# A change to a kernel

A Trainium2 kernel in Tile. Each change is traced through the code before it is run; then its result is given, and at the end why.

## The inputs

From the reference program:

~~~python
D_MODEL = 1024
BATCH = 1
SEQ = 256
DEPTH = 2
HEAD_DIM = 64
EPS = 1e-6
S5_WIDTH = 256
S5_GROUP = 16
S5_GROUPS = S5_WIDTH // S5_GROUP
S5_STATE = 64
CONV_WIDTH = D_MODEL - S5_WIDTH
CONV_HEADS = CONV_WIDTH // HEAD_DIM
CONV_K = 3
IN_EVEN = S5_WIDTH + 3 * CONV_WIDTH
MOBA_HEADS = 4
NSA_HEADS = 12
NSA_KV_HEADS = 2
NSA_GROUP = NSA_HEADS // NSA_KV_HEADS
MOBA_W = MOBA_HEADS * HEAD_DIM
NSA_W = NSA_HEADS * HEAD_DIM
KV_W = NSA_KV_HEADS * HEAD_DIM
IN_ODD = 3 * MOBA_W + NSA_W + 6 * KV_W + 3 * NSA_HEADS
MOBA_BLOCK = 256
MOBA_TOPK = 3
CMP_BLOCK = 32
CMP_STRIDE = 16
CMP_HIDDEN = 256
SEL_BLOCK = 64
SEL_TOPK = 8
WINDOW = 512
Q_BLOCK = 64
FORCED_SCORE = 1e4
N_GROUPS = 4
EXPERTS_PER_GROUP = 4
N_EXPERTS = N_GROUPS * EXPERTS_PER_GROUP
EXPERT_TOPK = 2
EXPERT_FF = 256
kernel_name = 'hybrid_s5_conv_moba_nsa_hmoe'
~~~

The reference program's inputs, by name, type and shape:

~~~text
x: float32 [1, 256, 1024]
ev_norm_mix: float32 [1, 1024]
ev_w_in: float32 [1, 1024, 2560]
ev_w_out: float32 [1, 1024, 1024]
s5_lam_re: float32 [1, 16, 64]
s5_lam_im: float32 [1, 16, 64]
s5_log_dt: float32 [1, 16]
s5_b_re: float32 [1, 16, 64, 16]
s5_b_im: float32 [1, 16, 64, 16]
s5_c_re: float32 [1, 16, 16, 64]
s5_c_im: float32 [1, 16, 16, 64]
s5_d: float32 [1, 256]
s5_w_glu: float32 [1, 256, 256]
conv_w: float32 [1, 3, 768]
conv_b: float32 [1, 768]
od_norm_mix: float32 [1, 1024]
od_w_in: float32 [1, 1024, 2340]
od_w_out: float32 [1, 1024, 1024]
moba_q_norm: float32 [1, 64]
moba_k_norm: float32 [1, 64]
nsa_q_norm: float32 [1, 64]
nsa_kcmp_norm: float32 [1, 64]
nsa_ksel_norm: float32 [1, 64]
nsa_kwin_norm: float32 [1, 64]
cmp_pe_k: float32 [1, 32, 64]
cmp_w1_k: float32 [1, 2048, 256]
cmp_w2_k: float32 [1, 256, 64]
cmp_pe_v: float32 [1, 32, 64]
cmp_w1_v: float32 [1, 2048, 256]
cmp_w2_v: float32 [1, 256, 64]
moe_norm: float32 [2, 1024]
moe_w_group: float32 [2, 1024, 4]
moe_b_group: float32 [2, 4]
moe_w_expert: float32 [2, 1024, 16]
moe_b_expert: float32 [2, 16]
moe_w_gate: float32 [2, 16, 1024, 256]
moe_w_up: float32 [2, 16, 1024, 256]
moe_w_down: float32 [2, 16, 256, 1024]
~~~

## The kernel

This version passes the check below. Parts that the changes do not touch are left out, as marked.

~~~python
import math
from contextlib import ExitStack
import concourse.bass as bass
import concourse.tile as tile
from concourse import mybir
from concourse._compat import with_exitstack
F32 = mybir.dt.float32
F32R = mybir.dt.float32r
BF = mybir.dt.bfloat16
I32 = mybir.dt.int32
AF = mybir.ActivationFunctionType
OP = mybir.AluOpType
AX = mybir.AxisListType
EPS = 1e-6
RND = 12582912.0
LOG2E = 1.4426950408889634
LN2H, LN2L = 0.693359375, -2.12194440e-4
EXPC = (1 / 720, 1 / 120, 1 / 24, 1 / 6, 0.5, 1.0, 1.0)
NEG = -1e30
P = 128
_CST = {}
_SML = {}
_S5 = {}
def _table(d, items):
    o = 0
    for n, w in items:
        d[n] = (o, w)
        o += w
    return o
NCST = _table(_CST, [("tri", 128), ("iota", 64), ("cmask", 128), ("m01", 32), ("blk", 128), ("rep", 192), ("bm", 6),
                     ("least", 16), ("sel", 20)])
NSM0 = 8 * 3 + 12 + 32 + 128
NSML = _table(_SML, [("ldt", 8), ("lr", 8), ("li", 8), ("trig", 12), ("gcol", 32), ("ident", 128),
# ... lines 34 to 36 left out
EV_SPLIT = 'vvvvvvvvvvvvvvvvvvvv'
EV_STEPS = '0000000001111111111221111000'
EV_CONV = 'vvvvvv'
OD_SPLIT = 'vvvvvvvvvvvvvvppvvpppvvppppppppppppp'
OD_ORDER = 'T0 S3 C1 M3 E2 Q V-1 D'
EV_OUT_POOL = ()
OD_OUT_POOL = (1, 3, 5, 9, 11, 13)
OD_WAIT = {1: 3, 3: 3, 4: 2, 5: 3, 6: 1, 7: 3}
FIX = 6
OD_SLABS = [(0, 512), (512, 292), (804, 512), (1316, 512), (1828, 512)]
@with_exitstack
def tile_trunk(ctx: ExitStack, tc: tile.TileContext, x, cst, sml, s5c, ev_w_in, ev_w_out, od_w_in, od_w_out,
# ... lines 49 to 51 left out
    cpool = ctx.enter_context(tc.tile_pool(name="consts", bufs=1))
    ring = ctx.enter_context(tc.tile_pool(name="ring", bufs=10))
    big = ctx.enter_context(tc.tile_pool(name="big", bufs=1))
    psum = ctx.enter_context(tc.tile_pool(name="psum", bufs=2, space=bass.MemoryType.PSUM))
    def ps(tag, shape, dt=F32):
        return psum.tile(shape, dt, name=tag, tag=tag, bufs={"acc": 3, "mm": 2, "tp": 2, "o": 1}[tag])
    ctx.enter_context(tc.manual_schedule())
    h = big.tile([P, 2, 1024], F32, name="h")
    S = cpool.tile([P, NSML], F32, name="sml")
    C = cpool.tile([P, NCST], F32, name="cst")
    sy.dma_start(S[:, :NSM0], sml[:, :NSM0])
    def load_x(f):
        v = slice(f * 512, (f + 1) * 512)
        sy.dma_start(h[:, :, v], x[:, v].rearrange("(t p) n -> p t n", p=P))
    load_x(0)
    def cs(n):
        o, w = _CST[n]
        return C[:, o:o + w]
    def sm(n):
        o, w = _SML[n]
        return S[:, o:o + w]
    ident = sm("ident")
    zero = cpool.tile([P, P], BF, name="zero")
    ve.memset(zero, 0.0)
    spare = cpool.tile([P, 1], F32, name="spare")
    ve.memset(spare, 1.0)
    gcol = sm("gcol").rearrange("p (i c) -> p i c", i=4)
    def slab():
        return ring.tile([P, 2048], F32, name="slab")
    def load_ev(i, parts=1):
        out = []
        for k in range(2):
            s = slab().rearrange("p (i n) -> p i n", i=2)
            n = 2 // parts
            for m in range(parts):
                o = 4 * i + 2 * k + m * n
                sy.dma_start(s[:, m * n:(m + 1) * n], ev_w_in[o:o + n].rearrange("i p n -> p i n"))
                if o == 0:
                    load_x(1)
            out += [s[:, m].rearrange("p (c n) -> p c n", c=8) for m in range(2)]
        return out
    def load_od(i):
        off, n = OD_SLABS[i]
        out = []
        for k in range(2):
            s = slab()[:, :4 * n]
            sy.dma_start(s, bass.AP(tensor=od_w_in.tensor, offset=od_w_in.offset + off * 1024 + k * 4 * n,
                                    ap=[[8 * n, P], [1, 4 * n]]))
            out.append(s.rearrange("p (c n) -> p c n", c=4))
        return out
    def load_out(src):
        out = []
        for k in range(4):
            s = slab().rearrange("p (c n) -> p c n", c=2)
            sy.dma_start(s, src[k * 2 * P:(k + 1) * 2 * P, :].rearrange("(c p) n -> p c n", p=P))
            out += [s[:, 0], s[:, 1]]
        return out
    def expert(w, l, e):
        return w[l, e] if isinstance(e, int) else w[l, bass.ds(e, 1)].rearrange("o a b -> (o a) b")
    def load_expert(l, e, s=None):
        return [load_half(l, e, m, slab() if s is None else s[m]) for m in range(2)]
    def load_half(l, e, m, s):
        v = s.rearrange("p (k c n) -> p k c n", k=2, c=4)
        for k, w in enumerate((w_gate, w_up)):
            sy.dma_start(v[:, k], expert(w, l, e).rearrange("(p c) f -> p c f", c=8)[:, 4 * m:4 * m + 4])
        return v
    def load_down(l, es):
        out = []
        for e in es:
            s = slab().rearrange("p (c n) -> p c n", c=2)
            sy.dma_start(s, expert(w_down, l, e).rearrange("(p c) d -> p c d", c=2))
            out.append(s)
        return out
    MAGIC = float(0x5F3759DF)
    half = [slice(0, 64), slice(64, 128)]
    def rsq2(pool, y, v, shape, eng=None):
        e = eng or ve
        t = [pool.tile(list(shape), F32, name=f"rsq{i}_{len(shape)}_{shape[-1]}", bufs=2) for i in range(2)]
        e.tensor_scalar(y.bitcast(I32), v.bitcast(I32), -0.5, MAGIC, op0=OP.mult, op1=OP.add)
        e.tensor_scalar(t[0], v, -0.5, None, op0=OP.mult)
        for _ in range(3):
            e.tensor_tensor(t[1], y, y, op=OP.mult)
            e.tensor_tensor(t[1], t[1], t[0], op=OP.mult)
            if eng:
                e.tensor_scalar(t[1], t[1], 1.5, None, op0=OP.add)
                e.tensor_tensor(y, t[1], y, op=OP.mult)
            else:
                e.scalar_tensor_tensor(y, t[1], 1.5, y, op0=OP.add, op1=OP.mult)
    def sumsq(ss, t):
        junk = big.tile([P, 1024], BF, name="junk")
        ac.activation(junk, h[:, t], AF.Square, accum_out=ss[:, t:t + 1])
    def rstd(ss, eng=None):
        rs = big.tile([P, 2], F32, name="rs", bufs=2)
        (eng or ve).tensor_scalar(ss, ss, 1.0 / 1024, EPS, op0=OP.mult, op1=OP.add)
        rsq2(big, rs, ss, (P, 2), eng)
        return rs
    def root_rstd(ss, rs):
        e = [big.tile([P, 2], F32, name=f"rt{i}", bufs=2) for i in range(2)]
        ve.scalar_tensor_tensor(ss[:, 0], ss[:, 1], 1.0 / 1024, ss[:, 0], op0=OP.mult, op1=OP.add)
        ac.activation(e[0], ss[:, 0], AF.Sqrt)
        yield
        ve.reciprocal(rs, e[0])
        ve.tensor_tensor(e[1], rs, rs, op=OP.mult)
        ve.scalar_tensor_tensor(e[1], e[1], -0.5, ss[:, 0], op0=OP.mult, op1=OP.mult)
        ve.scalar_tensor_tensor(rs, e[1], 1.5, rs, op0=OP.add, op1=OP.mult)
    def new_ss():
        return big.tile([P, 2], F32, name="ss", bufs=2)
    def split(hi, lo, src, eng=None):
        ac.activation(hi, src, AF.Copy)
        (eng or ve).tensor_tensor(lo, src, hi.bitcast(F32), op=OP.subtract)
    def copy(i, o, s):
        if i % 2:
            ac.activation(o, s, AF.Copy)
        else:
            ve.tensor_copy(o, s)
    def col(v, c):
        return v[:, c * P:(c + 1) * P]
    def h_T(i):
        xh = big.tile([P, 8, 256], F32R, name="xh")
        xl = big.tile([P, 8, 256], F32R, name="xl")
# ... lines 172 to 188 left out
    def warm(n):
        p = ps("tp", [P, 512])
        for _ in range(n):
            pe.matmul(p.rearrange("p (a n) -> p a n", a=4), zero, zero[:, None, :].to_broadcast([P, 4, P]), start=True,
                      stop=True)
    def late_consts():
        nonlocal identb, trib, cmaskb, onesb, wr
        identb = cpool.tile([P, P], BF, name="identb")
        po.tensor_copy(identb, ident)
        trib = cpool.tile([P, P], BF, name="trib")
        po.tensor_copy(trib, cs("tri"))
        cmaskb = cpool.tile([P, P], BF, name="cmaskb")
        po.tensor_copy(cmaskb, cs("cmask"))
        onesb = cpool.tile([P, P], BF, name="onesb")
# ... lines 203 to 209 left out
    def even():
        with tc.tile_pool(name="even", bufs=1, reuse_waits="tile") as sp:
            order = [("u", 0), ("u", 1)] + [(k, j) for j in range(6) for k in ("xc", "gc", "gb")]
            W, slabs = {}, {}
            def weights(i):
                if i < 20:
                    wh = sp.tile([P, 8, P], F32R, name="w", bufs=6)
                    wl = sp.tile([P, 8, P], F32R, name="w", bufs=6)
                    W[i] = [wh, wl]
                    if i:
                        parts(i, 0, 8)
            def parts(i, a, b):
                wh, wl = W[i][:2]
                split(wh[:, a:b], wl[:, a:b], slabs[i // 4][i % 4][:, a:b], po if EV_SPLIT[i] == 'p' else ve)
# ... lines 224 to 238 left out
            def mm(i, c0, c1):
                if c0 == 0:
                    W[i].append(ps("mm" if i > 1 else "acc", [P, 256]))
                wh, wl, p = W[i]
                for n, (a, b) in enumerate(((wh, xh), (wh, xl), (wl, xh))):
                    for c in range(c0, c1):
                        pe.matmul(p, a[:, c], b[:, c], start=(c == 0 and n == 0), stop=(c == 7 and n == 2))
                return p
# ... lines 247 to 260 left out
            rB = sp.tile([P, 2, 256], F32, name="rB")
            yh = big.tile([P, 8, 256], F32R, name="yh")
            yl = big.tile([P, 8, 256], F32R, name="yl")
            uT = sp.tile([P, 2, 256], F32, name="uT")
            z = sp.tile([P, 258], F32, name="z")
# ... lines 266 to 271 left out
            for i, (k, j) in enumerate(order):
# ... lines 273 to 288 left out
                elif k == "xc":
                    st["xc"] = sp.tile([P, 256], F32, name="xc")
                    tt(st["xc"], p, rB[:, 1], op=OP.mult)
                elif k == "gc":
                    tt(z[:, 2:], p, st["xc"], op=OP.mult)
                    cv = sp.tile([P, 256], F32, name="cv")
# ... lines 295 to 300 left out
                else:
                    y = sp.tile([P, 256], F32, name="yb", tag="xc")
                    tt(y, p, st["cv"], op=OP.mult)
                    split(yh[:, 2 + j], yl[:, 2 + j], y)
                if i == 17:
                    dense = Dense(lambda: sp.tile([P, 1024], F32R, name="w", bufs=6), 1024,
# ... lines 307 to 315 left out
    class Dense:
        def __init__(s, alloc, n, units, yh, yl, pool):
            s.alloc, s.n, s.units, s.yh, s.yl, s.pool, s.W, s.done = alloc, n, units, yh, yl, pool, {}, 0
        def weights(s, k):
            while s.done < min(k, len(s.units)):
                _, v, o = s.units[s.done]
                wh, wl = s.alloc(), s.alloc()
                ac.activation(wh, v[:, o:o + s.n], AF.Copy)
                (po if s.done in s.pool else ve).tensor_tensor(wl, v[:, o:o + s.n], wh.bitcast(F32), op=OP.subtract)
                s.W[s.done] = wh, wl
                s.done += 1
        def mm(s, i, t, acc, first, last, fs=None):
            c = s.units[i][0]
            wh, wl = s.W[i]
            for m, (a, b) in enumerate(((s.yh, wh), (s.yl, wh), (s.yh, wl))):
                for f in fs or range(s.n // 512):
                    pe.matmul(acc[t, f], a[:, c, t * P:(t + 1) * P], b[:, f * 512:(f + 1) * 512],
                              start=(first and m == 0), stop=(last and m == 2))
# ... lines 334 to 350 left out
        def add(s, t, f, acc):
            o = s.units[-1][2] if s.n == 512 else f * 512
            v = h[:, t, o:o + 512]
            ve.tensor_tensor(v, v, acc[t, f], op=OP.add)
            if not t or o < 512:
                half_sum(t, o // 512)
            if not t and o:
                x_in["xh"] = big.tile([P, 2, 8, P], F32R, name="xhm", tag="xh")
                first_part(0)
    class S5:
        def __init__(s, sp):
            s.sp = sp
        def first(s):
            sp = s.sp
            s.T = T = lambda n, shape=(P, 8), dt=F32: sp.tile(list(shape), dt, name=n)
# ... lines 366 to 412 left out
        def load(s):
            s.cw = s.sp.tile([P, NS5], F32, name="s5c")
            sy.dma_start(s.cw, s5c)
            s.glu = s.cw[:, _S5["glu"][0]:][:, :_S5["glu"][1]]
        def prep(s):
            T = s.T
# ... lines 419 to 426 left out
            W = T("s5W", (P, 4, 8))
# ... lines 428 to 473 left out
            def cmul(o, a, b):
                tt(y1, a, b2(b[:, 0]), op=OP.mult)
                tt(y2, a, b2(b[:, 1]), op=OP.mult)
                tt(o[:, 0], y1[:, 0], y2[:, 1], op=OP.subtract)
                tt(o[:, 1], y1[:, 1], y2[:, 0], op=OP.add)
# ... lines 479 to 487 left out
            w12 = s.sp.tile([P, 2, 4, 8, 16], F32, name="s5w", tag="s5X")
# ... lines 489 to 501 left out
            E = T("s5E", (P, 2, 8, 64))
# ... lines 503 to 531 left out
            s.Oc = Oc = s.sp.tile([P, 4, 2, 8, 16], F32, name="s5Oc", tag="s5Bc")
# ... lines 533 to 536 left out
        def shuffle(s, uT):
            sp = s.sp
            s.uT = uT
            uS = sp.tile([P, 2, 4, 64], F32, name="uS")
            ve.tensor_copy(uS, uT.rearrange("p i (c s) -> p i s c", s=4))
            s.u4 = u4 = sp.tile([P, 9, 64], F32, name="u4")
            ve.memset(u4[:, 8], 0.0)
            for k in range(4):
                for m in range(4):
                    sy.dma_start(u4[32 * k:32 * k + 32, m:8:4], uS[32 * m:32 * m + 32, :, 3 - k])
        def spread(s, v, i):
            Z = s.Z[i % 2]
            for q in range(2):
                sl, o = slice(64 * q, 64 * q + 64), slice(16 * q, 16 * q + 16)
                copy(1, Z[sl, :, :, o].rearrange("p r a h -> p (r a) h"), v[sl].rearrange("p r a h -> p (r a) h"))
            return Z
        def steps(s, yh, yl):
# ... lines 554 to 556 left out
            def rows(r):
                for q in range(2):
                    sl, o = slice(64 * q, 64 * q + 64), slice(16 * q, 16 * q + 16)
                    copy(q, s.Bk[sl, :, :, o], s.Bc[sl, :, r].rearrange("p k a h -> p a k h"))
# ... lines 561 to 581 left out
            D = sp.tile([P, 2, 8, 64], F32, name="s5D", tag="s5Bk")
            t12 = sp.tile([P, 2, 2, 8, 64], F32, name="s5t", tag="s5ET")
# ... lines 584 to 587 left out
            Z = [s.spread(s.Bc[:, l], l) for l in range(2)]
            yield
            pk = [ps("tp", [P, 4, P]) for _ in range(2)]
            def lag(l):
                for i in range(2):
                    f = lambda v: v[:, 4 * i:4 * i + 4].rearrange("p a h -> p (a h)")
                    pe.matmul(pk[i][:, l], f(Z[l][:, 0]), f(Cb[:, 0]), start=True, stop=False)
                    pe.matmul(pk[i][:, l], f(Z[l][:, 1]), f(Cb[:, 1]), start=False, stop=True)
# ... lines 596 to 619 left out
            X = T("s5X", (P, 2, 8, 65))
# ... lines 621 to 628 left out
            Z = [s.spread(s.Oc[:, t], t) for t in range(2)]
# ... lines 630 to 632 left out
            def out(t):
                for i in range(2):
                    for r in range(2):
                        for m in range(4):
                            sl = slice(32 * m, 32 * m + 32)
                            pe.matmul(p[i][sl, t], Z[t][:, r, 4 * i + m], X[:, r, 4 * i + m, 0:64],
                                      start=False, stop=True, skip_group_check=True, tile_position=(0, 32 * m))
# ... lines 640 to 647 left out
            for t in (2, 3):
                out(t)
            yT = sp.tile([P, 2, 256], F32, name="s5yT", tag="uS")
            for i in range(2):
                ac.activation(yT[:, i].rearrange("p (c t) -> p t c", t=4), p[i], AF.Gelu_apprx_tanh)
            yield
            glu = s.glu.rearrange("p (k m) -> p k m", k=2)
            for m in range(2):
                p = ps("tp", [P, 256])
                for k in range(2):
                    pe.matmul(p, glu[:, k, m * P:(m + 1) * P], yT[:, k], start=(k == 0), stop=(k == 1))
                sg = sp.tile([P, 256], F32, name="s5g", tag=f"s5Z{m}")
                ac.activation(sg, p, AF.Sigmoid)
                tt(sg, sg, yT[:, m], op=OP.mult)
                split(yh[:, m], yl[:, m], sg)
            yield
    def odd():
        with tc.tile_pool(name="odd", bufs=1, reuse_waits="tile") as sp:
            T = lambda n, shape, dt=F32, bufs=1, tag=None: sp.tile(list(shape), dt, name=n, bufs=bufs, tag=tag or n)
            tt, ts, tr, stt = ve.tensor_tensor, ve.tensor_scalar, ve.tensor_reduce, ve.scalar_tensor_tensor
            gk_m, gkc, gks, gkw = [sm("gain")[:, i:i + 1] for i in (1, 3, 4, 5)]
            slabs = {0: load_od(0), 2: load_od(2)}
            w1 = []
            for src in (cw1k, cw1v):
                w1.append([])
                for k in range(2):
                    s = slab().rearrange("p (j n) -> p j n", j=8)
                    sy.dma_start(s, src[k * 1024:(k + 1) * 1024, :].rearrange("(j p) n -> p j n", p=P))
                    w1[-1].append(s)
            slabs[1] = load_od(1)
            jobs = []
            def work():
                for j in list(jobs):
                    if next(j, jobs) is jobs:
                        jobs.remove(j)
            pieces = [(0, 0, 256), (0, 256, 256), (1, 0, 292), (2, 0, 256), (2, 256, 256), (3, 0, 256), (3, 256, 256),
                      (4, 0, 256), (4, 256, 256)]
            order = (0, 1, 3, 2, 4, 5, 7, 6, 8)
            W, acc, after = {}, {}, {}
            wtile = lambda: T("w", (P, 584), F32R, 7)
            nq = 0
            def prep(q):
                if q < 36:
                    s, o, n = pieces[order[q // 4]]
                    if s not in slabs:
                        slabs[s] = load_od(s)
                    v = slabs[s][q % 4 // 2][:, 2 * (q % 2):2 * (q % 2) + 2, o:o + n]
                    w = [wtile()[:, :2 * n].rearrange("p (c n) -> p c n", c=2) for _ in range(2)]
                    split(w[0], w[1], v, po if OD_SPLIT[q] == 'p' else ve)
                    W[q] = w
            def quantum():
                nonlocal nq
                if nq < 36:
                    q, nq = nq, nq + 1
                    i, c0 = order[q // 4], 2 * (q % 4)
                    prep(q + 2)
                    n = pieces[i][2]
                    if c0 == 0:
                        if n > 256:
                            acc[i] = [ps("acc", [P, 512])[:, :n] for _ in range(2)]
                        else:
                            p = ps("mm", [P, 2, 256])
                            acc[i] = [p[:, t] for t in range(2)]
                    wh, wl = W.pop(q)
                    for m, (a, b) in enumerate(((xh, wh), (xh, wl), (xl, wh))):
                        for k in range(2):
                            for t in range(2):
                                pe.matmul(acc[i][t], a[:, c0 + k, t * P:(t + 1) * P], b[:, k],
                                          start=(c0 + k == 0 and m == 0 and (n > 256 or t == 0)),
                                          stop=(c0 + k == 7 and m == 2), skip_group_check=True)
                    if c0 == 6:
                        jobs.append(after[i])
                work()
            def quanta(n):
                for _ in range(n):
                    quantum()
            fl = big.tile([P, 2, 16, 64], F32, name="fl", tag="yh")
            po.memset(fl, 0.0)
            ss = new_ss()
            prep(0)
            xh, xl, more = h_T(1)
            for c in more:
                if c:
                    quantum()
                else:
                    prep(1)
                if c < 4:
                    sumsq(ss, c // 2)
            rs = rstd(ss, po)
            heads = lambda v: v.rearrange("p (h d) -> p h d", h=4)
            def head_rms(i):
                sq = T("sq", (P, 2, 4, 64), tag="hn", bufs=3)
                s, r = T("hss", (P, 2, 4), bufs=2), T("hrs", (P, 2, 4), bufs=2)
                for t in range(2):
                    ac.activation(sq[:, t], heads(acc[i][t]), AF.Square, scale=rs[:, t:t + 1])
                tr(s[:, :, :, None], sq, axis=AX.X, op=OP.add)
                po.tensor_scalar(s, s, 1.0 / 64, EPS, op0=OP.mult, op1=OP.add)
                rsq2(sp, r, s, (P, 2, 4), po)
                po.tensor_tensor(r, r, rs[:, :, None].to_broadcast([P, 2, 4]), op=OP.mult)
                return r
            kS = [T(f"kS{m}", (P, 2, 2, 256), F32R) for m in range(2)]
            kmS = [T(f"kmS{m}", (P, 4, 256), F32R) for m in range(2)]
            def keys(i):
                r = head_rms(i)
                for _ in range(OD_WAIT[i]):
                    yield
                N = []
                for k in range(2):
                    n = T("hn", (P, 2, 2, 2, 64), bufs=3)
                    for t in range(2):
                        tt(n[:, t], heads(acc[i][t])[:, 2 * k:2 * k + 2, None, :].to_broadcast([P, 2, 2, 64]),
                           r[:, t, 2 * k:2 * k + 2, None, None].to_broadcast([P, 2, 2, 64]), op=OP.mult)
                    N.append(n)
                    yield
                for k in range(2):
                    p = ps("tp", [P, 2, 2, P])
                    for hd in range(2):
                        for t in range(2):
                            pe.transpose(p[:, hd, t], N[k][:, t, hd].rearrange("p c d -> p (c d)"), ident)
                    v = p.rearrange("p h t n -> p h (t n)")
                    if i == 1:
                        (o, lo), g = [s[:, :, k] for s in kS], (gks, gkw)[k]
                    else:
                        (o, lo), g = [s[:, 2 * k:2 * k + 2] for s in kmS], gk_m
                    ac.activation(o, v, AF.Copy, scale=g)
                    stt(lo, v, g, o.bitcast(F32), op0=OP.mult, op1=OP.subtract)
                    yield
            g8 = T("g8", (P, 3))
            ts(g8, sm("gain")[:, 0:3], 0.125, None, op0=OP.mult)
            qS = {}
            def queries(i):
                r = head_rms(i)
                for _ in range(OD_WAIT[i]):
                    yield
                n = T("hn", (P, 2, 4, 64), bufs=3)
                for t in range(2):
                    tt(n[:, t], heads(acc[i][t]), r[:, t, :, None].to_broadcast([P, 4, 64]), op=OP.mult)
                yield
                g = g8[:, 0:1] if i == 6 else g8[:, 2:3]
                q = T("qS", (P, 2, 2, 256), F32R, 3)
                p = ps("tp", [P, 2, 2, P])
                for j in range(2):
                    for t in range(2):
                        pe.transpose(p[:, j, t], n[:, t, 2 * j:2 * j + 2].rearrange("p h d -> p (h d)"), ident)
                v = p.rearrange("p j t n -> p j (t n)")
                for k in range(2):
                    ac.activation(q[half[k], k], v[half[k]], AF.Copy, scale=g[half[k]])
                for k in range(2):
                    stt(q[half[1 - k], k], v[half[k]], g[half[k]], q[half[k], k].bitcast(F32), op0=OP.mult,
                        op1=OP.subtract)
                qS[i] = q
                if 3 < i < 6:
                    yield
                    yield from batch(i)
            vsw, vm = T("vsw", (P, 2, 2, 128)), T("vm", (P, 2, 256))
            gates = T("gates", (P, 2, 3, 2, 6))
            def plain_values(i):
                o = vm if i == 8 else vsw.rearrange("p t b n -> p t (b n)")
                for t in range(2):
                    ac.activation(o[:, t], acc[i][t][:, 0:256], AF.Copy, scale=rs[:, t:t + 1])
                if i == 2:
                    for t in range(2):
                        ac.activation(gates[:, t].rearrange("p b k g -> p (b k g)"), acc[2][t][:, 256:292], AF.Sigmoid,
                                      scale=rs[:, t:t + 1])
                yield
            E = big.tile([P, 2048], F32, name="early", tag="yl")
            kd = E[:, 0:1024].rearrange("p (t h a d) -> p t h a d", t=2, h=4, a=2)
            w2c = E[:, 1024:1280].rearrange("p (c i n) -> p c i n", c=2, i=2)
            hid, hT = E[:, 1280:1536], E[:, 1536:1792].rearrange("p (c n) -> p c n", c=2)
            kc, kn = E[:, 1792:1920], E[0:64, 1920:2048].rearrange("p (c n) -> p c n", c=2)
            pev = sm("pe").rearrange("p (i j) -> p i j", i=2)
            w2 = sm("w2").rearrange("p (i c n) -> p i c n", i=2, c=2)
            po.tensor_copy(w2c, w2.rearrange("p i c n -> p c i n"))
            kcS, vpad = T("kcS", (P, 224), F32R), T("vpad", (96, 2, 6, 64))
            po.memset(kcS.bitcast(F32), 0.0)
            def blocks(i):
                for t in range(2):
                    ac.activation(kd[:, t], heads(acc[i][t])[:, :, None, :].to_broadcast([P, 4, 2, 64]), AF.Copy,
                                  scale=rs[:, t:t + 1])
                yield
                for i in range(2):
                    p = ps("tp", [P, 2, 2, P])
                    for hd in range(2):
                        for t in range(2):
                            pe.transpose(p[:, hd, t], kd[:, t, 2 * i + hd].rearrange("p a d -> p (a d)"), ident)
                    for r in range(2):
                        v = p[half[r]]
                        iv = bass.AP(tensor=v.tensor, offset=v.offset + r, ap=[v.ap[0], [2, 16], [256, 2], [16, 15]])
                        o = fl[half[r], i].rearrange("p s (h n) -> p s h n", h=2)[:, :, :, 0:15]
                        tt(o, iv, pev[half[r], i, :, None, None].to_broadcast([64, 16, 2, 15]), op=OP.add)
                    yield
            def compressed(ph):
                ac.activation(hid, ph, AF.Gelu_apprx_tanh)
                yield
                p = ps("tp", [P, 2, P])
                for c in range(2):
                    pe.transpose(p[:, c], hid[:, c * P:(c + 1) * P], ident)
                ve.tensor_copy(hT, p)
                yield
                p = ps("tp", [P, P])
                for c in range(2):
                    pe.matmul(p, hT[:, c], w2c[:, c].rearrange("p i n -> p (i n)"), start=(c == 0), stop=(c == 1))
                ac.activation(kc, p, AF.Copy)
                css, crs, sq = T("css", (P, 1)), T("crs", (P, 1)), T("csq", (P, 64), tag="hn", bufs=3)
                ac.activation(sq, p[:, 0:64], AF.Square, accum_out=css)
                po.tensor_scalar(css, css, 1.0 / 64, EPS, op0=OP.mult, op1=OP.add)
                rsq2(sp, crs, css, (P, 1), po)
                for _ in range(2):
                    yield
                ts(kn, kc[0:64, None, 0:64].to_broadcast([64, 2, 64]), crs[0:64], None, op0=OP.mult)
                yield
                p = ps("tp", [P, 512])
                pe.transpose(p[:, 0:64], kn.rearrange("p c d -> p (c d)"), ident[0:64, 0:64])
                rep = cs("rep").rearrange("p (h m) -> p h m", h=2)
                for hd in range(2):
                    pe.matmul(p[0:96, 128 + 128 * hd:256 + 128 * hd], rep[:, hd], kc, start=True, stop=True,
                              skip_group_check=True)
                v = p[:, 0:64].rearrange("p (h n) -> p h n", h=2)[:, :, 0:16]
                o = kcS[:, 0:64].rearrange("p (h m n) -> p h m n", h=2, m=2)
                ac.activation(o[:, :, 0], v, AF.Copy, scale=gkc)
                stt(o[:, :, 1], v, gkc, o[:, :, 0].bitcast(F32), op0=OP.mult, op1=OP.subtract)
                for hd in range(2):
                    tt(vpad[:, hd], p[0:96, None, 192 + 128 * hd:256 + 128 * hd].to_broadcast([96, 6, 64]),
                       cs("bm")[0:96, :, None].to_broadcast([96, 6, 64]), op=OP.mult)
                yield
                yield from batch(3)
            m01 = cs("m01").rearrange("p (t n) -> p t n", t=2)
            madd = T("madd", (P, 2, 16))
            ts(madd, m01, 1e30, NEG, op0=OP.mult, op1=OP.add)
            pcT = {}
            def batch(i):
                g0 = 2 * (i - 3)
                sc = T("sc", (P, 2, 2, 6, 16))
                po.memset(sc, 0.0)
                s = T("sb", (P, 2, 2, 2, 16))
                bcg = lambda m: m[:, :, None, :].to_broadcast([P, 2, 2, 16])
                for k in range(2):
                    p = ps("acc", [P, 512])
                    for t in range(2):
                        for g in range(2):
                            o = 32 * (2 * t + g)
                            pe.matmul(p[:, o:o + 192], qS[i][:, k, g, t * P:(t + 1) * P], kcS[:, 32 * k:32 * k + 192],
                                      start=True, stop=True, skip_group_check=True)
                    v = p[:, 0:128].rearrange("p (t g m n) -> p t g m n", t=2, g=2, m=2)
                    tt(s[:, k], v[:, :, :, 0], bcg(madd), op=OP.add)
                    tt(s[:, k], v[:, :, :, 1], s[:, k], op=OP.add)
                yield
                sf = s.rearrange("p k t g n -> p (k t g) n")
                cm = T("cm", (P, 8))
                tr(cm[:, :, None], sf, axis=AX.X, op=OP.max)
                tt(sf, sf, cm[:, :, None].to_broadcast([P, 8, 16]), op=OP.subtract)
                yield
                ac.activation(s, s, AF.Exp)
                yield
                for k in range(2):
                    tt(s[:, k], s[:, k], bcg(m01), op=OP.mult)
                tr(cm[:, :, None], sf, axis=AX.X, op=OP.add)
                ts(cm, cm, 1e-30, None, op0=OP.max)
                ve.reciprocal(cm, cm)
                yield
                c4 = cm.rearrange("p (k t g) -> p k t g", k=2, t=2)
                tt(c4, c4, gates[:, :, 0, :, g0:g0 + 2].rearrange("p t k g -> p k t g"), op=OP.mult)
                for k in range(2):
                    tt(sc[:, k, :, g0:g0 + 2], s[:, k], c4[:, k, :, :, None].to_broadcast([P, 2, 2, 16]), op=OP.mult)
                yield
                p = ps("tp", [P, 2, 2, P])
                for k in range(2):
                    for t in range(2):
                        pe.transpose(p[0:96, k, t], sc[:, k, t].rearrange("p g n -> p (g n)"), ident)
                v = T("pcT", (96, 2, 2 * P), bufs=2)
                ac.activation(v, p[0:96].rearrange("p k t n -> p k (t n)"), AF.Copy)
                pcT[g0] = pcT[g0 + 1] = v
            units = [(g, t, k) for g in range(6) for t, k in ((0, None), (1, 0), (1, 1))]
            units += [(g, t, None) for g in (6, 7) for t in range(2)]
            nu = len(units)
            U = [{} for _ in units]
            ready = set()
            O = {}
            def shape(u):
                g, t, k = units[u]
                if g > 5:
                    return [(0, 0), (1, 0)], 256, (t + 1) * P
                if t == 0:
                    return [(0, 0), (0, 1), (1, 0), (1, 1)], P, P
                return [(k, 0), (k, 1)], 256, 256
            def scores(u):
                g, t, hk = units[u]
                parts, w, nk = shape(u)
                i, j = (3 + g // 2, g % 2) if g < 6 else (6, g - 6)
                p = U[u]["s"] = ps("acc", [P, 512])
                for n, k in enumerate((0, 1) if hk is None else (hk,)):
                    for m in range(2):
                        if g < 6:
                            o, r = p[:, 256 * n:][:, :2 * w].rearrange("p (b n) -> p b n", b=2), kS[m][:, k, :, 0:w]
                        else:
                            o, r = p[:, 256 * n:256 * n + 256], kmS[m][:, 2 * j + k]
                        pe.matmul(o, qS[i][:, k, j, t * P:(t + 1) * P], r, start=(m == 0 and n == 0), stop=False,
                                  skip_group_check=True)
                v = p.rearrange("p (q n) -> p q n", n=w)[:, :, nk - P:nk]
                pe.matmul(v, identb, cmaskb[:, None, :].to_broadcast([P, len(parts), P]), start=False, stop=True,
                          skip_group_check=True)
            def maxima(u):
                parts, w, nk = shape(u)
                mx = U[u]["m"] = T("mx", (P, 4), bufs=3)[:, :len(parts)]
                tr(mx[:, :, None], U[u]["s"].rearrange("p (q n) -> p q n", n=w)[:, :, :nk], axis=AX.X, op=OP.max,
                   negate=True)
            def exps(u):
                parts, w, nk = shape(u)
                su, pr = T("su", (P, 4), bufs=3)[:, :len(parts)], T("pr", (P, 512), bufs=3)
                for q in range(len(parts)):
                    ac.activation(pr[:, q * nk:(q + 1) * nk], U[u]["s"][:, q * w:q * w + nk], AF.Exp,
                                  bias=U[u]["m"][:, q:q + 1], accum_out=su[:, q:q + 1])
                U[u].update(su=su, pr=pr)
            def scaled(u):
                g, t, hk = units[u]
                parts, w, nk = shape(u)
                su, pr, n = U[u]["su"], U[u]["pr"], len(parts)
                ve.reciprocal(su, su)
                if g < 6:
                    k = slice(0, 2) if hk is None else slice(hk, hk + 1)
                    v = su.rearrange("p (k b) -> p k b", b=2)
                    tt(v, v, gates[:, t, 1:3, k, g].rearrange("p b k -> p k b"), op=OP.mult)
                if n == 4:
                    v = pr.rearrange("p (q n) -> p q n", q=4)
                    tt(v, v, su[:, :, None].to_broadcast([P, 4, P]), op=OP.mult)
                else:
                    for q in range(n):
                        v = pr[:, q * nk:(q + 1) * nk]
                        ts(v, v, su[:, q:q + 1], None, op0=OP.mult)
            def turned(u):
                parts, w, nk = shape(u)
                n = len(parts) * nk
                p, pT = ps("tp", [P, 512]), T("pT", (P, 512), bufs=3)
                for c in range(n // P):
                    pe.transpose(p[:, c * P:(c + 1) * P], U[u]["pr"][:, c * P:(c + 1) * P], ident)
                ac.activation(pT[:, :n], p[:, :n], AF.Copy)
                U[u]["pT"] = pT
            def values(u):
                g, t, hk = units[u]
                if hk == 0:
                    return
                us = [u] if hk is None else [u - 1, u]
                parts, w, nk = shape(u)
                if t == 0:
                    O[g] = ps("o", [P, 256])
                o = O[g]
                ops = []
                for v in us:
                    for q, (k, b) in enumerate(shape(v)[0]):
                        for c in range(t + 1):
                            ops.append((b, c, k, U[v]["pT"][:, q * nk + c * P:q * nk + (c + 1) * P]))
                first, n = [t == 0] * 2, len(ops)
                for b, c, k, r in sorted(ops, key=lambda x: x[:3]):
                    v = vsw[:, c, b, 64 * k:64 * k + 64] if g < 6 else vm[:, c, (2 * (g - 6) + k) * 64:][:, :64]
                    pe.matmul(o[half[k], t * P:(t + 1) * P], v, r, start=first[k], stop=(g > 5), skip_group_check=True,
                              tile_position=(0, 64 * k))
                    first[k] = False
                if t == 1:
                    if g < 6:
                        for k in range(2):
                            pe.matmul(o[half[k]], vpad[:, k, g], pcT[g][:, k], start=False, stop=True,
                                      skip_group_check=True, tile_position=(0, 64 * k))
                    c = (2 + g) % 8
                    split(yh[:, c], yl[:, c], o)
                    ready.add(g)
            after.update({0: blocks(0), 1: keys(1), 7: keys(7), 2: plain_values(2), 8: plain_values(8)})
            after.update({i: queries(i) for i in (3, 4, 5, 6)})
            quanta(9)
            ph = ps("o", [P, 256])
            for j in range(16):
                for i in range(2):
                    pe.matmul(ph[half[i]], fl[:, i, j], w1[i][j // 8][:, j % 8], start=(j == 0), stop=(j == 15),
                              tile_position=(0, 64 * i))
                if j % 4 == 3:
                    work()
            jobs.append(compressed(ph))
            quanta(4)
            yh = big.tile([P, 8, 256], F32R, name="yh")
            yl = big.tile([P, 8, 256], F32R, name="yl")
            dense, nd = None, 0
            for i in range(-3, nu + 1):
                for c in OD_ORDER.split():
                    if c == 'Q':
                        quanta(3 if i == -3 else 1)
                    elif c == 'D':
                        if dense and nd < 8 and nd in ready:
                            dense.weights(nd + 3)
                            for t in range(2):
                                dense.mm(nd, t, low, nd == 0, nd == 7)
                            nd += 1
                    else:
                        j = i + int(c[1:])
                        if 0 <= j < nu:
                            dict(S=scores, C=scaled, M=maxima, E=exps, T=turned, V=values)[c[0]](j)
                if nq == 36 and not dense and not jobs:
                    wo = load_out(od_w_out)
                    dense = Dense(lambda: wtile()[:, :512], 512,
                                  [((2 + i) % 8, wo[i], o) for o in (0, 512) for i in range(8)], yh, yl,
                                  OD_OUT_POOL)
                    dense.weights(2)
                    low = {(t, 0): ps("mm", [P, 512]) for t in range(2)}
            while nd < 8:
                dense.weights(nd + 3)
                for t in range(2):
                    dense.mm(nd, t, low, nd == 0, nd == 7)
                nd += 1
            for t in range(2):
                v = h[:, t, 0:512]
                tt(v, v, low[t, 0], op=OP.add)
                half_sum(t, 0)
            high = {(t, 0): ps("acc", [P, 512]) for t in range(2)}
            dense.run(8, 16, high, 3, {}, 3, 1, router_in)
    x_in = {}
    def turn_h(t, c0, n, tag, eng):
        q = ps(tag, [P, 4, P])[:, :n]
        for c in range(n):
            pe.transpose(q[:, c], col(h[:, t], c0 + c), ident)
        copy(eng, x_in["xT"][:, c0:c0 + n, t * P:(t + 1) * P], q)
    def half_sum(t, f):
        if t + f == 0:
            x_in["ss"] = big.tile([P, 2, 2], F32, name="ssm")
        junk = big.tile([P, 1024], BF, name="junk")
        ac.activation(junk[:, :512], h[:, t, f * 512:(f + 1) * 512], AF.Square, accum_out=x_in["ss"][:, f, t:t + 1])
    def first_part(t):
        ac.activation(x_in["xh"][:, t], h[:, t].rearrange("k (c p) -> k c p", c=8), AF.Copy)
    def router_in():
        x_in["xT"] = big.tile([P, 8, 256], F32, name="xT", tag="xl")
        turn_h(0, 0, 4, "mm", 0)
    def moe(l, out_of):
        with tc.tile_pool(name=f"moe{l}", bufs=1, reuse_waits="tile") as sp:
            T = lambda n, shape, dt=F32, bufs=1: sp.tile(list(shape), dt, name=n, bufs=bufs)
            tt, ts, tr, stt = ve.tensor_tensor, ve.tensor_scalar, ve.tensor_reduce, ve.scalar_tensor_tensor
            gcl = gcol[:, 2 + l]
            Gs = T("Gs", (P, 2, 192), F32R)
            po.memset(Gs.bitcast(F32), 0.0)
            L = T("L", (P, 2, 20))
            rb = sm("rb").rearrange("p (l n) -> p l n", l=2)[:, l]
            pT = T("pT", (P, 2, P))
            xl = big.tile([P, 2, 8, P], F32R, name="xlm", tag="yh")
            def lo(t, e):
                v = h[:, t].rearrange("k (c p) -> k c p", c=8)
                e.tensor_tensor(xl[:, t], v, xh[:, t].bitcast(F32), op=OP.subtract)
            def logits(t):
                part = ps("acc", [P, P])
                for c in range(8):
                    o, g = 20 * (8 * l + c), 32 * (c % 4)
                    pe.matmul(part[g:g + 32], wr[:, o:o + 32], xT[:, c, t * P:(t + 1) * P], start=(c < 4), stop=(c > 3),
                              tile_position=(0, g))
                copy(t, pT[:, t], part)
            ss, xT, xh = x_in["ss"], x_in["xT"], x_in["xh"]
            lo(0, po)
            turn_h(0, 4, 4, "mm", 1)
            half_sum(1, 1)
            turn_h(1, 0, 4, "tp", 0)
            turn_h(1, 4, 2, "tp", 0)
            turn_h(1, 6, 2, "acc", 1)
            first_part(1)
            ve.tensor_scalar(ss[:, 0], ss[:, 0], 1.0 / 1024, EPS, op0=OP.mult, op1=OP.add)
            rs = big.tile([P, 2], F32, name="rs", bufs=2)
            root = root_rstd(ss, rs)
            next(root)
            logits(0)
            for _ in root:
                pass
            logits(1)
            for t in range(2):
                p = ps("tp", [P, 20])
                pe.matmul(p, pT[:, t], cs("sel"), start=True, stop=True)
                ve.scalar_tensor_tensor(L[:, t], p, rs[:, t:t + 1], rb, op0=OP.mult, op1=OP.add)
            gl = L[:, :, 0:4]
            el = L[:, :, 4:20].rearrange("p t (g e) -> p t g e", g=4)
            v5 = L.rearrange("p t (s i) -> p (t s) i", i=4)
            vi = v5[:, :, :, None].to_broadcast([P, 10, 4, 4])
            vj = v5[:, :, None, :].to_broadcast([P, 10, 4, 4])
            beat = T("beat", (P, 10, 4, 4))
            tt(beat, vj, vi, op=OP.subtract)
            tt(beat, beat, cs("least").rearrange("p (i j) -> p i j", i=4)[:, None].to_broadcast([P, 10, 4, 4]), op=OP.is_ge)
            rank = T("rank", (P, 2, 5, 4))
            tr(rank.rearrange("p t s i -> p (t s) i")[:, :, :, None], beat, axis=AX.X, op=OP.add)
            og = T("og", (P, 2, 4))
            ts(og, rank[:, :, 0], 0.5, None, op0=OP.is_lt)
            re = rank[:, :, 1:5]
            ogb = og[:, :, :, None].to_broadcast([P, 2, 4, 4])
            M = T("M", (P, 2, 4, 4), BF)
            for t in range(2):
                stt(M[:, t], re[:, t], 1.5, ogb[:, t], op0=OP.is_lt, op1=OP.mult)
            Mf = M.rearrange("p t g e -> p t (g e)")
            warm(7)
            pc = ps("mm", [P, 3, 16])
            pe.matmul(pc[:, 0], trib, Mf[:, 0], start=True, stop=True)
            pe.matmul(pc[:, 1], onesb, Mf[:, 0], start=True, stop=False)
            pe.matmul(pc[:, 1], trib, Mf[:, 1], start=False, stop=True)
            for t in range(2):
                pe.matmul(pc[:, 2], onesb, Mf[:, t], start=(t == 0), stop=(t == 1))
            sl = T("sl", (P, 2, 16))
            ve.scalar_tensor_tensor(sl, pc[:, 0:2], 1.0, Mf, op0=OP.add, op1=OP.mult)
            Pm = T("Pm", (P, 2, 896), F32R)
            nd = 16 - FIX
            sd, ids, Q = T("sd", (P, 2, nd)), T("ids", (P, nd), I32), T("Q", (P, nd, nd))
            slx, nmax = T("slx", (P, 2, 16)), T("nmax", (P, 1), I32)
            def places(a, b):
                n, w = b - a, 64 if a < 12 else 32
                o = 64 * a if a < 12 else 768 + 32 * (a - 12)
                for t in range(2):
                    v = sl[:, t, a:b] if a < FIX else sd[:, t, a - FIX:b - FIX]
                    tt(Pm[:, t, o:o + n * w].rearrange("p (e s) -> p e s", e=n), v[:, :, None].to_broadcast([P, n, w]),
                       cs("iota")[:, None, 0:w].to_broadcast([P, n, w]), op=OP.is_equal)
            def turned(o, v):
                x = T("turned", (P, 2, nd, nd))
                tt(x, Q[:, None].to_broadcast([P, 2, nd, nd]), v[:, :, None, :].to_broadcast([P, 2, nd, nd]), op=OP.mult)
                tr(o[:, :, :, None], x, axis=AX.X, op=OP.add)
            def arrange():
                n, key, r, b = T("n", (P, 16)), T("key", (P, nd)), T("r", (P, nd)), T("b", (P, nd))
                io = lambda i: cs("iota")[:, i:i + nd]
                ve.tensor_copy(n, pc[:, 2])
                stt(key, n[:, FIX:], 16.0, io(0), op0=OP.mult, op1=OP.add)
                x = T("order", (P, nd, nd))
                tt(x, key[:, :, None].to_broadcast([P, nd, nd]), key[:, None, :].to_broadcast([P, nd, nd]), op=OP.is_gt)
                tr(r[:, :, None], x, axis=AX.X, op=OP.add)
                ts(b, r, 3.5, 32.0, op0=OP.is_lt, op1=OP.mult)
                stt(r, b, 10.0 / 32, r, op0=OP.mult, op1=OP.add)
                tt(Q, io(3)[:, :, None].to_broadcast([P, nd, nd]), r[:, None, :].to_broadcast([P, nd, nd]), op=OP.is_equal)
                tt(x, Q, io(FIX - 1)[:, None, :].to_broadcast([P, nd, nd]), op=OP.mult)
                tr(key[:, :, None], x, axis=AX.X, op=OP.add)
                ve.tensor_copy(ids, key)
                turned(sd, sl[:, :, FIX:])
                tt(n[:, FIX:], n[:, FIX:], b, op=OP.add)
                tr(nmax, n, axis=AX.X, op=OP.max)
                ve.tensor_copy(slx, sl)
                tt(slx[:, :, FIX:], slx[:, :, FIX:], b[:, None, :].to_broadcast([P, 2, nd]), op=OP.add)
            places(0, 4)
            lo(1, ve)
            O, Gf = T("O", (P, 2, 2, 4, 4)), T("G", (P, 2, 16))
            def gate_values():
                gm, ge = T("gm", (P, 2, 1)), T("ge", (P, 2, 4))
                tr(gm, gl, axis=AX.X, op=OP.max)
                tt(ge, gl, gm.to_broadcast([P, 2, 4]), op=OP.subtract)
                for t in range(2):
                    stt(O[:, 0, t], re[:, t], 0.5, ogb[:, t], op0=OP.is_lt, op1=OP.mult)
                tt(O[:, 1], M, O[:, 0], op=OP.subtract)
                Of = O.rearrange("p k t g e -> p k t (g e)")
                ov, m = T("ov", (P, 2, 2, 16)), T("m", (P, 2, 2))
                tt(ov, Of, L[:, None, :, 4:20].to_broadcast([P, 2, 2, 16]), op=OP.mult)
                tr(m[:, :, :, None], ov, axis=AX.X, op=OP.add)
                w = T("w", (P, 4, 2))
                tt(w[:, 0], m[:, 1], m[:, 0], op=OP.subtract)
                ac.activation(ge, ge, AF.Exp)
                ac.activation(w[:, 0], w[:, 0], AF.Exp)
                tr(w[:, 1, :, None], ge, axis=AX.X, op=OP.add)
                ts(w[:, 2], w[:, 0], 1.0, None, op0=OP.add)
                tt(w[:, 1], w[:, 1], w[:, 2], op=OP.mult)
                ve.reciprocal(w[:, 2], w[:, 1])
                tt(w[:, 3], w[:, 2], w[:, 0], op=OP.mult)
                tt(ov, Of, w[:, 2:4, :, None].to_broadcast([P, 2, 2, 16]), op=OP.mult)
                tt(Gf, ov[:, 0], ov[:, 1], op=OP.add)
                Gp = T("Gp", (P, 2, 16))
                ve.tensor_copy(Gp[:, :, 0:FIX], Gf[:, :, 0:FIX])
# ... lines 1205 to 1210 left out
            PT = T("PT", (P, 7, 2, P), F32R)
# ... lines 1212 to 1247 left out
            def ptrans(g):
                p = ps("tp", [P, 2, 2, P])
                n = 2 if g < 3 else 1
                for jj in range(n):
                    for t in range(2):
                        pe.transpose(p[:, jj, t], pair(t, 2 * g + jj).bitcast(F32), ident)
                ac.activation(PT[:, 2 * g:2 * g + n], p[:, :n], AF.Copy)
            wgu, wd, pgu, ys = {}, {}, {}, {}
            who = {}
            def of(j):
                if j not in who:
                    a, b = (2 * j, 2 * j + 2) if j < 6 else (12, 16)
                    who[j] = [i if i < FIX else nc.values_load(ids[0:1, i - FIX:i - FIX + 1], min_val=FIX, max_val=15,
                                                               engines=(mybir.EngineType.SP,)) for i in range(a, b)]
                return who[j]
# ... lines 1263 to 1276 left out
            def downs(j):
                wd[j] = load_down(l, of(j))
            def up(j, c0=0, c1=8):
                if c0 == 0:
                    pgu[j] = ps("mm", [P, 2, 256])
                p = pgu[j]
                n = len(wgu[j])
                w = P // n
                for c in range(c0, c1):
                    for k in range(n):
                        o = P * (j % 2) + w * k
                        pe.matmul(p[w * k:w * k + w], xgs[j // 2][:, c, o:o + w], wgu[j][k][c // 4][:, :, c % 4],
                                  start=(c == 0), stop=(c == 7), tile_position=(0, w * k))
            def act(j):
                p = pgu.pop(j)
                si = T("si", (P, 256), bufs=2)
                ac.activation(si, p[:, 0], AF.Silu, scale=rsl[:, j:j + 1])
                a = T("act", (P, 2, P), bufs=2)
                ve.scalar_tensor_tensor(a, p[:, 1].rearrange("k (p c) -> k c p", c=2), gs[:, j:j + 1],
                                        si.rearrange("k (p c) -> k c p", c=2), op0=OP.mult, op1=OP.mult)
                return a
            def turn(j, a):
                pt = ps("tp", [P, 2, P])
                for c in range(2):
                    pe.transpose(pt[:, c], a[:, c], ident)
                aT = T("aT", (P, 2, P), bufs=2)
                ve.tensor_copy(aT, pt)
                return aT
            def down(j, f):
                if f == 0:
                    ys[j] = [big.tile([P, 2, 512], F32R, name=n + "p", tag=n) for n in ("xl", "yl")]
                py = ps("acc" if f else "o", [P, 512])
                n = len(wd[j])
                w = P // n
                for c in range(2):
                    for k in range(n):
                        v = slice(w * k, w * k + w)
                        pe.matmul(py[v], aT[:, c, v], wd[j][k][:, c, f * 512:(f + 1) * 512],
                                  start=(c == 0), stop=(c == 1), tile_position=(0, w * k))
                split(ys[j][0][:, f], ys[j][1][:, f], py)
            def scatter(j, f, q=None, first=True, last=True):
                yh, yl = ys[j]
                q = q or [ps("acc", [P, 512]) for t in range(2)]
                for n, v in enumerate((yh, yl)):
                    for t in range(2):
                        pe.matmul(q[t], PT[:, j, t], v[:, f], start=(first and n == 0), stop=(last and n == 1))
                for t in range(2 * last):
                    v = h[:, t, f * 512:(f + 1) * 512]
                    tt(v, v, q[t], op=OP.add)
                    if out_of and j == 6:
                        sy.dma_start(out[t * P:(t + 1) * P, f * 512:(f + 1) * 512], v)
                return q
# ... lines 1329 to 1379 left out
    def overflow(sp, l, xT, sl, Gf, rs, xfree):
        T = lambda n, shape, dt=F32, bufs=1: sp.tile(list(shape), dt, name=n, bufs=bufs)
# ... lines 1382 to 1387 left out
        with tc.For_i(0, 16, 1) as e:
            fw = [big.tile([P, 2048], F32, name="fw0", tag="yl"), xfree.rearrange("p c n -> p (c n)")]
# ... lines 1390 to 1410 left out
            fd = big.tile([P, 2048], F32, name="fd", tag="yl")
# ... lines 1412 to 1424 left out
def _layout(i):
# ... lines 1426 to 1430 left out
    def hid(v):
        return v.reshape(*v.shape[:-1], P, 8).swapaxes(-1, -2).reshape(v.shape)
    def put(a, table, name, v):
        o, w = table[name]
        a[:, o:o + w] = np.asarray(v, z).reshape(P, w)
# ... lines 1436 to 1460 left out
    put(sml, _SML, "gain", np.stack([np.tile(f[n_][0], 2) for n_ in (
# ... lines 1462 to 1489 left out
def kernel(**inputs):
# ... lines 1491 to 1495 left out
    for name, a in _layout(inputs).items():
        a = np.ascontiguousarray(a)
        arrays[f"in_{name}_dram"] = a
        args.append(nc.dram_tensor(f"in_{name}_dram", a.shape, mybir.dt.from_np(a.dtype), kind="ExternalInput").ap())
    args.append(nc.dram_tensor("out_0_dram", (256, 1024), F32, kind="ExternalOutput").ap())
# ... lines 1501 to 1505 left out
~~~

## The check

Each version is built for the chip and then run in the instruction-level simulator with its race detector on. The run must end, and the outputs must be finite and agree with the reference within bounds. A version can fail by a data race, a semaphore race, a deadlock, NaN or inf, wrong values, a read of memory that it has not written, or a refusal by the build. The simulator fills memory that was never written with NaN and refuses most reads of bytes that still belong to an earlier tile. Tile gives a tile its slot at its first write; tiles of one tag take their slots in the order in which the code first writes them, while other ready work may be reordered; a deadlock over slots is found when the kernel is built. The race detector takes semaphore waits and drains, with what follows from them, as order. Queue order serves between TensorE's matmuls and transposes, except in the row-tile case below; on another engine it does not order a compute instruction's write after an earlier compute instruction's read, whatever the distance. It also counts as data races, when nothing orders them, two engines on one PSUM bank and 32-partition quadrant, reads included; two matmuls from different row tiles of one tiling mode into one bank and quadrant; and two Pool instructions in which different Q7 cores both read or both write the same 16 partitions, the cores being counted from each operand's start partition. A wait on an engine's compute instruction covers its earlier compute instructions. Most reads of SBUF or PSUM bytes last written under another tensor's name are refused, padding included.

## Change 1, to the kernel above

~~~diff
--- before.py
+++ after.py
@@ -825,6 +825,7 @@
                     ac.activation(kd[:, t], heads(acc[i][t])[:, :, None, :].to_broadcast([P, 4, 2, 64]), AF.Copy,
                                   scale=rs[:, t:t + 1])
                 yield
+                yield
                 for i in range(2):
                     p = ps("tp", [P, 2, 2, P])
                     for hd in range(2):
@@ -839,6 +840,7 @@
             def compressed(ph):
                 ac.activation(hid, ph, AF.Gelu_apprx_tanh)
                 yield
+                yield
                 p = ps("tp", [P, 2, P])
                 for c in range(2):
                     pe.transpose(p[:, c], hid[:, c * P:(c + 1) * P], ident)
@@ -852,7 +854,7 @@
                 ac.activation(sq, p[:, 0:64], AF.Square, accum_out=css)
                 po.tensor_scalar(css, css, 1.0 / 64, EPS, op0=OP.mult, op1=OP.add)
                 rsq2(sp, crs, css, (P, 1), po)
-                for _ in range(2):
+                for _ in range(3):
                     yield
                 ts(kn, kc[0:64, None, 0:64].to_broadcast([64, 2, 64]), crs[0:64], None, op0=OP.mult)
                 yield
@@ -1021,7 +1023,7 @@
                 if j % 4 == 3:
                     work()
             jobs.append(compressed(ph))
-            quanta(4)
+            quanta(6)
             yh = big.tile([P, 8, 256], F32R, name="yh")
             yl = big.tile([P, 8, 256], F32R, name="yl")
             dense, nd = None, 0
~~~

### Trace

1. The diff, hunk by hunk.
   - `blocks`: one more `yield` between the `kd` copies and the transposes (E/tag `yl`, `fl`, PSUM `tp`).
   - `compressed`: one more `yield` after the Gelu into `hid`.
   - `compressed`: `range(2)` becomes `range(3)` before `kn`, so `yield from batch(3)` starts later (tags `sc`, `sb`, `cm`, all bufs=1; PSUM `acc`, `tp`).
   - `quanta(4)` becomes `quanta(6)`: projection quanta run further ahead of the attention loop (tags `w`, `mm`, `qS`).

2. Time base. Each `quantum` ends in `work()`, which advances every job once in list order. How many quanta run in `for c in more` depends on `h_T`, which is partly left out; call it m. The printed lines fix m in the passing code. `queries(3)` is appended at q11 and needs five calls (three waits, `n`, `qS`), while `scores(0)` at i=-3 precedes its Q and reads `qS[3]`. With m=3, `quanta(9)` ends at q11 and the four `work()` calls around the ph matmuls give the other four. With m=2 only q11 to q14 run first, four calls, and `qS[3]` is missing. An upper bound comes in step 5.

3. `blocks(0)`, appended at q3. Now: q3 copies, q4 nothing, q5 and q6 write `fl`, q7 ends. The ph matmuls read `fl` after q11. Is `acc[0]` held longer? No: `kd` is still copied at q3, before piece 3 takes its `mm` slot at q8. This hunk closes.

4. `compressed`, appended after the fourth `work()`, so its first call is q12.
   - Before: q12 Gelu, q13 `hT`, q14 `kc`/`css`, q15 wait, q16 `kn`, q17 `kcS`/`vpad`, then batch(3) on q18 to q23.
   - After: q12 Gelu, q13 nothing, q14 `hT`, q15 `kc`/`css`, q16 and q17 waits, q18 `kn`, q19 `kcS`/`vpad`, then batch(3) on q20 to q25.
   - Its six parts are: `sc` memset with scores; maxima; Exp; mask and sum; `c4` with writes of `sc`; transposes of `sc`.

5. `queries(4)`. Piece 4 is order[4], so it is appended at q19. `OD_WAIT[4]` is 2: q19 and q20 yield, q21 writes `n`, q22 writes `qS[4]`, and q23 starts `batch(4)`. Before the change, q23 ran the last part of batch(3) first, since `compressed` stands earlier in `jobs`, then the first part of batch(4): just sequential. An m of 4 or more would push batch(3) past that point in the passing code, with the cycle of step 6, so m is 3.

6. Does batch(4) now start inside batch(3)? At q23 `compressed` runs part four, then `queries(4)` runs part one of batch(4). There `sc = T("sc", ...)` and `po.memset(sc, 0.0)` ask for the only `sc` slot, whose old tile is still to be written at q24 and transposed at q25. Then `s = T("sb", ...)` is first written on VectorE by `tt(s[:, k], v[:, :, :, 0], bcg(madd), op=OP.add)`. The old `sb` is last read at q24 by `tt(sc[:, k, :, g0:g0 + 2], s[:, k], ...)`, also on VectorE and behind that write. The Trainium skill (PSUM page) gives VectorE a strict FIFO queue, and `manual_schedule` leaves the code's order. The q23 write waits for a release that needs the q24 read, and the q24 read waits behind the q23 write. That is a cycle with one slot, and no timing opens it.

7. Could an additional slot exist? `T` in `odd` defaults to `bufs=1`, and `sc`, `sb` and `cm` pass no bufs. None exists.

8. `quanta(6)`. The loop begins at nq=18: i=-3 takes q18 to q20, then q=23+i. Piece 4 takes an `mm` tile at q16, after `acc[1]` was last read at q11. `qS[6]` would be written at q33 (i=10), well after `scores(5)` at i=2 and the planned batch(3) reads. These close.

9. E against `yl`. E's last read is at q19 (`kc` by the rep matmuls). The new `yl` is first written by `values(2)` at i=3, which is q26. This closes. Part six of batch(3) at q25 (i=2) would also precede that reader of `pcT[0]`, so relative to attention the shift is harmless. PSUM `acc` at q20: piece 2's tiles were last read at q15, leaving room beside `scores(0)`.

10. Weighing. The only fault found is the overlap of batch(3) and batch(4) at q23 on tags with one slot. It holds on every schedule that keeps the code's order, and the build meets it before any value is computed. The forecast is a deadlock over slots.

Verdict before the run: it deadlocks (chance of passing: 4 in 100).

### Result

The version deadlocked.

~~~text
DeadlockException: Deadlock detected!
Tile slab_4641 (needed by I-4642, InstDMACopy from kernel.py::116) is waiting for a slot of tag 'slab' (without tag= or offset=, a tile's tag is its name) of pool 'ring' (bufs=10); all of that tag's slots are held by slab_3172, slab_3174, slab_3322, slab_3324, slab_4146, slab_4148, slab_4150, slab_4152, slab_4635, slab_4638.
Tile sc_3397 (needed by I-3398, InstMemset from kernel.py::883) is waiting for a slot of tag 'sc' (without tag= or offset=, a tile's tag is its name) of pool 'odd' (bufs=1); all of that tag's slots are held by sc_3258.
Tile sb_3399 (needed by I-3405, InstTensorTensor from kernel.py::894) is waiting for a slot of tag 'sb' (without tag= or offset=, a tile's tag is its name) of pool 'odd' (bufs=1); all of that tag's slots are held by sb_3260.
If the tiles on a line above must be live at the same time, raise bufs= for their tag or give some of them another tag.
  line 1503, in kernel: with tile.TileContext(nc) as tc:
~~~

## Trying a fix

Step 6 found it: `sc_3397` and `sb_3399` of batch(4) wait for `sc_3258` and `sb_3260` of batch(3). Each batch must start two calls later, batch(5) included; waits after `qS[i] = q` leave the `mm` reads in place, which larger `OD_WAIT` would not.

~~~diff
--- before.py
+++ after.py
@@ -798,5 +798,6 @@
                 qS[i] = q
                 if 3 < i < 6:
-                    yield
+                    for _ in range(3):
+                        yield
                     yield from batch(i)
             vsw, vm = T("vsw", (P, 2, 2, 128)), T("vm", (P, 2, 256))
~~~

Batch(3) spans q20 to q25, batch(4) q25 to q30 and batch(5) q30 to q35; in each shared call the older job stands first. `pcT[2]` is written at q30 before its reader at q32, and `pcT[4]` at q35 before q38. No tile is added and the `mm` reads stay put. The slab line should vanish as a consequence of the stall. The remaining risk lies in the left-out lines and the shifted attention order. Chance of passing: 87 in 100.

The patched version passed the check.

The run, in the simulator and not on a chip, bears out the cure: every hunk stays, and the overlap between batches goes. "Each batch must start two calls later" is too strong: by the code, one call clears `sb`, since part five then comes first and the `sc` memset waits only on Pool. That was not run, nor was `bufs=2` for `sc` and `sb`. "Batch(3) spans q20 to q25" takes m=3 from step 5; `h_T` is partly left out.

## Why change 1 failed

The rule, shown by the message together with the code, is that a one-slot tag is handed on only after the old tile's last access. A new first write that stands ahead of that access on the same in-order queue can never run. Before the change, the last part of `batch(3)` ran ahead of the first part of `batch(4)`, because `compressed` stands earlier in `jobs`.

On a chip. The build stops while the instructions are being ordered, so no program exists and nothing reaches a chip.

The trace in hindsight. The forecast was right, and step 6 decided it.

Step 5 is false: "An m of 4 or more would push batch(3) past that point in the passing code, with the cycle of step 6". With m=4 its parts fall on quanta 19 to 24, so the last `sb` read is at 23, ahead of `batch(4)`. By this count the cycle would begin only at m=5.

Step 2's "The printed lines fix m in the passing code" holds all the same: q3 does `jobs.append(after[i])`, and `after` is filled only behind the `for c in more` loop, so m is at most 3.

The value m=3 was therefore right, though step 5 gave no sound upper bound for it. That `manual_schedule` keeps code order was assumed in step 6; the deadlock agrees.

To carry over. When yields are added to one of several interleaved generators that share single-slot tags, count on which turn each last reads the shared tile and on which the next one first writes it. An overlap passes only if the last read stands ahead of the new write on the same queue or does not depend on it.
